# A change to a kernel

A Trainium2 kernel in Tile for eight cores. Each change is traced through the code before it is run; then its result is given, and at the end why.

## The inputs

From the reference program:

~~~python
D_MODEL = 1024
BATCH = 1
SEQ = 512
DEPTH = 2
CHUNK = 64
N_MIXERS = 2
POOL_WINDOWS = (2, 4, 8, 16)
N_POOL_GROUPS = len(POOL_WINDOWS)
POOL_GROUP_DIM = D_MODEL // N_POOL_GROUPS
CONV_WIDTH = 3
D_FF = ((8 * D_MODEL // 3 + 255) // 256) * 256
N_SUB = 3
N_MOD = 3
RMS_EPS = 1e-6
N_POOL_LAYERS = (DEPTH + 1) // 2
N_CONV_LAYERS = DEPTH // 2
DEPTH_2 = 1
D_MIX = D_MODEL
SB_HEADS = 8
SB_HEAD_DIM = 64
D_SB = SB_HEADS * SB_HEAD_DIM
D_RG = D_MIX - D_SB
RG_BLOCKS = 8
RG_BLOCK_DIM = D_RG // RG_BLOCKS
CONV_WIDTH_2 = 4
RG_C = 8.0
D_IN_PROJ = 3 * D_SB + 2 * D_RG
Q_BLOCK = 128
PEER_HEADS = 8
PEER_N_KEYS = 128
PEER_N_EXPERTS = PEER_N_KEYS * PEER_N_KEYS
PEER_D_KEY = 256
PEER_HALF = PEER_D_KEY // 2
PEER_TOPK = 16
TOKEN_CHUNK = 128
EPS = 1e-6
_drawn_inputs = setup_float32
def setup_float32(seed=0):
    out = dict(first_inputs(seed))
    for name, value in second_inputs(seed + 1).items():
        if name != "x":
            out[name + "_2"] = value
    return out
def setup_float32(seed=0):
    import zlib
    import numpy as np
    out = dict(_drawn_inputs(seed))
    spreads = {}
    factors = {'q_norm_2': 5.19,
     'k_norm_2': 5.398,
     'rg_b_a_2': 32.041,
     'rg_b_x_2': 8.0,
     'out_norm_sb_2': 9.241,
     'out_norm_rg_2': 9.088,
     'norm_ffn_2': 9.897}
    for name, (base, spread) in spreads.items():
        noise = np.random.default_rng([zlib.crc32(name.encode()), seed]).standard_normal(out[name].shape)
        drawn = base * np.exp(spread * noise) if base else spread * noise
        out[name] = __import__('jax').numpy.asarray(drawn.astype(out[name].dtype))
    for name, factor in factors.items():
        out[name] = (out[name] * factor).astype(out[name].dtype)
    return out
def setup_inputs():
    return {k: jnp.asarray(v).astype(jnp.bfloat16) for k, v in setup_float32(0).items()}
~~~

## The kernel

This version passes the check below. Parts that the changes do not touch are left out, as marked.

~~~python
import numpy as np
import concourse.bass as bass
import concourse.tile as tile
from concourse import mybir
BF = mybir.dt.bfloat16
F16 = mybir.dt.float16
F32 = mybir.dt.float32
I32 = mybir.dt.int32
U32 = mybir.dt.uint32
A = mybir.AluOpType
AF = mybir.ActivationFunctionType
AX = mybir.AxisListType
G8 = [list(range(8))]
ALL = ("core_a", "core_b", "hbm")
EPS = 1e-6
FW = (128, 128, 96)
def D(name, ap):
    pass
def input_shard_spec():
    return {
        "ffn_w_out": (None, None, ALL, None),
        "conv_w_out": (None, ALL, None),
# ... lines 23 to 30 left out
        "peer_u_2": (None, ALL, None),
        "peer_v_2": (None, ALL, None),
    }
def bc(ap, pos, shape):
    return ap.unsqueeze(pos).to_broadcast(shape)
def kernel(tc, ins, outs):
    nc = tc.nc
    out = outs[0]
    V, S, P, T, Q = nc.vector, nc.scalar, nc.gpsimd, nc.tensor, nc.sync
    pid = nc.partition_id()
    from contextlib import ExitStack
    with ExitStack() as es:
        cp = es.enter_context(tc.sbuf_pool(name="const", bufs=1))
        ps = es.enter_context(tc.psum_pool(name="ps", bufs=2))
# ... lines 45 to 50 left out
        def mm(shape=(128, 512), dt=F32, tag="mm", bufs=5):
            return ps.tile(list(shape), dt, name="ps_" + tag, tag=tag, bufs=bufs)
        def st(shape, dt=F32):
            return mm(shape, dt, tag="st", bufs=2)
        def sb(shape, dt, tag, bufs=2):
            return pools[0].tile(list(shape), dt, name=tag, tag=tag, bufs=bufs)
        def x8(shape, dt, name):
            return early.tile(list(shape), dt, name=name, tag="x8", bufs=4)
        def x4(shape, dt, name):
            return pools[0].tile(list(shape), dt, name=name, tag="x4", bufs=5)
        def one(shape, dt, name, pool=None):
            return (pool or cp).tile(list(shape), dt, name=name, tag=name, bufs=1)
        ME = mybir.EngineType
        prow = one([56, 128], BF, "prow")
        Q.dma_start(out=prow[0:8, :], in_=ins["c"][0].rearrange("(k p) -> k p", p=128))
        S.dma_start(out=prow[8:56, :], in_=ins["norm_g"][:, :, :].rearrange("l s (k p) -> (l s k) p", p=128))
        ada_t = {}
        def hold(dma, gate_):
            if gate_ is not None:
                tc.add_manual_dep(
                    dma.ins, gate_.ins.name,
                    mybir.DependencyInfo(mybir.DependencyClass.Sync, mybir.DependencyReason.DATA), reason="load window",
                )
        def load_ada(l, u, gate_=None, parts=1):
            t = wp.tile([128, 8, 384], BF, name="ada", tag="ada", bufs=3)
            n = 8 // parts
            for i in range(parts):
                hold(
                    Q.dma_start(
                        out=t[:, i * n : i * n + n, :],
# ... lines 81 to 89 left out
        for b in range(4):
            (S if b % 2 else Q).dma_start(out=xn[:, b, :], in_=xsrc[:, b, :])
        load_ada(0, 0, None, 2)
        brow = one([72, 2, 128], BF, "brow")
        S.dma_start(out=brow[:], in_=ins["ada_b"][:, :].rearrange("l (c p) -> c l p", p=128))
        win_t, wout_t = {}, {}
        def load_win(l, i, gate_=None, parts=1):
            w = wp.tile([128, 8, 2, 352], BF, name="win", tag="win", bufs=2)
            n = 8 // parts
            for j in range(parts):
                for h in range(2):
                    hold(
                        Q.dma_start(
                            out=w[:, j * n : j * n + n, h, :],
# ... lines 104 to 110 left out
        def load_wout(l, i, gate_=None):
            o = wp.tile([128, 3, 1024], BF, name="wout", tag="wout", bufs=2)
            hold(Q.dma_start(out=o[:, 0:2, :], in_=ins["ffn_w_out"][l, i, 0:256, :].rearrange("(f p) d -> p f d", p=128)), gate_)
            hold(Q.dma_start(out=o[0:96, 2, :], in_=ins["ffn_w_out"][l, i, 256:352, :]), gate_)
            wout_t[(l, i)] = o
        xo = early.tile([96, 1024], BF, name="xo", tag="xo", bufs=1)
        poolw = one([128, 4, 2, 256], BF, "poolw", wp)
        def load_first(g_):
            load_win(0, 0, g_, 2)
            for s in range(2):
                halo = (pid * 32 + 496) % 512 if s == 0 else pid * 32 + 240
                hold(Q.dma_start(out=xo[s * 48 : s * 48 + 16, :], in_=ins["x"][0, bass.ds(halo, 16), :]), g_)
                hold(Q.dma_start(out=xo[s * 48 + 16 : s * 48 + 48, :], in_=ins["x"][0, bass.ds(pid * 32 + s * 256, 32), :]), g_)
            load_wout(0, 0, g_)
            load_ada(0, 1, g_)
            load_ada(0, 2, g_)
            hold(Q.dma_start(out=poolw[:], in_=ins["pool_w"][0].rearrange("g (k p) n -> p g k n", p=128)), g_)
        inv = np.zeros((8, 2 * 4 * 32 + 1), np.float32)
        for c in range(8):
# ... lines 130 to 137 left out
        PROW = 56
# ... lines 139 to 147 left out
            def dup(r0, n, src):
                P.dma_start(
                    out=prow1[r0 : r0 + n, :].rearrange("r (h c) -> r h c", h=2), in_=src.unsqueeze(1).to_broadcast([n, 2, 64]),
                )
# ... lines 152 to 172 left out
        P.iota(posS[:], [[1, 50]], base=1, channel_multiplier=0, allow_small_or_imprecise_dtypes=True)
        prm = one([128, 109], F32, "prm")
        cond = one([128, 8], F16, "cond")
        bias = one([128, 2, 72], F32, "bias")
        def ada_mm(l, u, dst):
            p_ = st([128, 3])
            for m in range(3):
                for k in range(8):
                    T.matmul(
                        p_[:, m : m + 1], ada_t[(l, u)][:, k, m * 128 : m * 128 + 128], cond[:, k : k + 1],
                        start=k == 0, stop=k == 7,
                    )
            return V.tensor_copy(dst, p_[:])
        def xchg(dst, src, stream=None, **pat):
            with tc.collective(replica_groups=G8, shared_outs=[dst], sems=1, stream=stream) as cc:
                inc = cc.remote_dma_broadcast_einops(dst, src, remote_sem=cc.sems[0], **pat)
                cc.wait_inc(cc.sems[0], inc, acquire=[dst])
        s1, sh, gate = {}, {}, {}
        def finish_mod(l, u, raw):
# ... lines 192 to 195 left out
            g0 = 8 + (l * 3 + u) * 8
            V.scalar_tensor_tensor(a_[:], mf[:, 8:16], 1.0, prm[:, g0 : g0 + 8], A.add, A.mult)
            g_ = one([128, 8], F32, f"gt{l}{u}")
            if u == 1:
                if l == 0:
                    V.tensor_tensor(g_[:], mf[:, 16:24], prm[:, 56:64], A.mult)
                else:
                    V.tensor_copy(g_[:], mf[:, 16:24])
            else:
                V.tensor_scalar_mul(g_[:], mf[:, 16:24], 0.5)
            s1[(l, u)], sh[(l, u)], gate[(l, u)] = a_, mf[:, 0:8], g_
        RS = 0.375
        def rsqrt(dst, src, scale, shape, tag, eps=EPS, alloc=sb):
            v = alloc(shape, F32, tag + "v")
            t = alloc(shape, F32, tag + "t")
            y = alloc(shape, F32, tag + "y")
            V.tensor_scalar(v[:], src, scale, eps, A.mult, A.add)
            V.tensor_scalar(y[:].bitcast(I32), v[:].bitcast(I32), -0.5, float(0x5F3759DF), A.mult, A.add)
            V.tensor_tensor(t[:], y[:], y[:], A.mult)
            V.tensor_tensor(t[:], t[:], v[:], A.mult)
            V.scalar_tensor_tensor(t[:], t[:], -10.0 / 3.0, t[:], A.add, A.mult)
            return V.scalar_tensor_tensor(dst, t[:], 5.0, y[:], A.add, A.mult)
# ... lines 218 to 221 left out
        S.activation(cond[:], prT_ps[:, 0:8], AF.Silu)
        V.tensor_copy(prm[:, 0:56], prT_ps[:])
        ssq = one([128, 4], F32, "ssq")
        for b in range(4):
            scr = early.tile([128, 1024], BF, name="scr", tag="scr", bufs=2)
            if b % 2:
                S.activation(scr[:], xn[:, b, :], AF.Square, accum_out=ssq[:, b : b + 1])
            else:
                V.scalar_tensor_tensor(scr[:], xn[:, b, :], 1.0, xn[:, b, :], A.mult, A.mult, accum_out=ssq[:, b : b + 1])
        m0s = one([128, 3], F32, "m0s")
# ... lines 232 to 238 left out
        for b in range(4):
            if b % 2:
                V.tensor_scalar(xh[:, b, :], xn[:, b, :], rs0[:, b : b + 1], RS, A.mult, A.mult)
            else:
                V.tensor_scalar(xh[:, b, :], xn[:, b, :], rs0[:, b : b + 1], RS, A.mult, A.mult)
        bps = st([128, 2, 72], BF)
# ... lines 245 to 249 left out
        for k in range(8):
# ... lines 251 to 253 left out
            if k % 2:
                S.activation(hm0[:, k, :], tp[:], AF.Identity, scale=s1[(0, 0)][:, k : k + 1], bias=sh[(0, 0)][:, k : k + 1])
            else:
                V.tensor_scalar(hm0[:, k, :], tp[:], s1[(0, 0)][:, k : k + 1], sh[(0, 0)][:, k : k + 1], A.mult, A.add)
        xs = []
# ... lines 259 to 265 left out
        def load_conv(g_):
            for j in range(3):
                hold(
                    Q.dma_start(
                        out=convw[:, :, j, :],
                        in_=ins["conv_w_in"][0, :, bass.ds(pid * 128 + j * 1024, 128)].rearrange("(k p) n -> p k n", p=128),
                    ),
                    g_,
                )
            hold(Q.dma_start(out=convo[:], in_=ins["conv_w_out"][0]), g_)
        def load_proj(g_, js):
            for j in js:
                hold(
                    Q.dma_start(
                        out=projw[:, :, j, :],
                        in_=ins["w_in_2"][0, :, bass.ds(pid * 64 + j * 512, 64)].rearrange("(k p) n -> p k n", p=128),
                    ),
                    g_,
                )
        def load_rg(g_):
            hold(Q.dma_start(out=rgw[:, 0, :], in_=ins["rg_w_a_2"][0, 0]), g_)
            hold(Q.dma_start(out=rgw[:, 1, :], in_=ins["rg_w_x_2"][0, 0]), g_)
        def load_skn(g_):
            hold(Q.dma_start(out=skn[:], in_=ins["peer_sub_keys_2"][0, bass.ds(pid, 1)].rearrange("h t n k -> n (h t) k")), g_)
        def evac_gate(dst, src, g, n):
            LASTP[0] = S.activation(dst, src, AF.Copy, scale=g)
        XO = [xs[s][:, :, 16:48] for s in range(2)]
        ST = ["A", "B"]
        LASTP = [None]
        LASTR = [None]
        hall = [None, None]
        part = [None, None]
        def send_h(s, h):
            r = x4([128, 8, 8, 32], F16, "hall")
            xchg(r[:].rearrange("p r k j -> p r (k j)"), h[:].rearrange("p k j -> p (k j)"), ST[s], repeat="R p f -> S p R f")
            hall[s] = r
        def send_part(s, pt, w):
            r = (x8 if w > 256 else x4)([128, 8, w], F16, "recv")
            xchg(r[:], pt[:].rearrange("p r k j -> p r (k j)"), ST[s], rearrange="R p S f -> S p R f")
            part[s] = r
        def c_ffn(s, l, i, u):
            rhs = (lambda k: hm0[:, k, s * 256 : s * 256 + 256]) if (l, i) == (0, 0) else (lambda k: hall_s[:, :, k, :])
            hall_s = hall[s]
            w = win_t[(l, i)]
            g = sb([128, 3, 256], F16, "g")
            for f, fw in enumerate(FW):
                pp_ = []
                for h in range(2):
# ... lines 314 to 317 left out
                    if h == 0:
                        sl = sb([128, 256], F32, "sl")
                        S.activation(sl[0:fw, :], p_[0:fw, :], AF.Silu)
                    else:
                        V.tensor_tensor(g[0:fw, f, :], sl[0:fw, :], p_[0:fw, :], A.mult)
                    yield
            wide = (l, i) == (0, 0)
            pt = x8([128, 8, 8, 48], F16, "part48") if wide else x4([128, 8, 8, 32], F16, "part")
            if wide:
                parts48[s] = pt
            w = wout_t[(l, i)]
            for dp in range(4):
# ... lines 330 to 336 left out
                for e in range(2):
                    dk = dp * 2 + e
                    dst = pt[:, :, dk, 16:48] if wide else pt[:, :, dk, :]
                    evac_gate(dst, p_[:, e, :].rearrange("p (r j) -> p r j", j=32), gate[(l, u)][:, dk : dk + 1], dk)
                if wide and dp % 2:
                    ks = slice(dp * 2 - 2, dp * 2 + 2)
                    V.tensor_copy(pt[:, 1:8, ks, 0:16], pt[:, 0:7, ks, 32:48])
                    if s == 0:
                        V.memset(pt[:, 0, ks, 0:16], 0.0)
                    else:
                        V.tensor_copy(pt[:, 0, ks, 0:16], parts48[0][:, 7, ks, 32:48])
                if dp == 3:
                    send_part(s, pt, 384 if wide else 256)
                yield
        uu = [sb([128, 258], F16, f"u{s}", 1) for s in range(2)]
        def c_conv(s):
            hs_ = hall[s]
            ps_ = {}
            for j in (1, 2, 0):
# ... lines 356 to 361 left out
                elif j == 2:
                    if s == 0:
                        V.memset(uu[0][:, 0:2], 0.0)
                    else:
                        V.tensor_copy(uu[1][:, 0:2], uu[0][:, 256:258])
                    V.tensor_tensor(uu[s][:, 2:258], cg[:], ps_[2][:], A.mult)
                else:
                    bg = sb([128, 256], F32, "bg")
                    S.activation(bg[:], ps_[0][:], AF.Copy)
# ... lines 371 to 388 left out
        def stat(x, tw, tag):
            sq = sb([128, 8, tw], BF, "sq" + tag)
            S.activation(sq[:], x, AF.Square)
            return sq
        def norm_mod(x, tw, a_, b_, dst, tag, sq=None, alloc=sb):
            sh_ = [128, 8, tw]
            y = alloc(sh_, F32, "y" + tag)
            P.tensor_tensor(y[:], x, bc(a_, 2, sh_), A.mult)
            if sq is None:
                sq = stat(x, tw, tag)
            p_ = st([128, tw])
            for k in range(8):
                T.matmul(p_[:], onesb[:], sq[:, k, :], start=k == 0, stop=k == 7)
            r = alloc([128, tw], F32, "rstd" + tag)
            rsqrt(r[:], p_[:], 1.0 / 1024, [128, tw], "rn" + tag, alloc=alloc)
            if b_ is None:
                return V.scalar_tensor_tensor(dst, y[:], RS, bc(r[:], 1, sh_), A.mult, A.mult)
            V.scalar_tensor_tensor(y[:], y[:], RS, bc(r[:], 1, sh_), A.mult, A.mult)
            return V.tensor_tensor(dst, y[:], bc(b_, 2, sh_), A.add)
        def reduce_(s, x, n, loads):
            p_ = st([128, 8, n // 8])
            for r in range(8):
                T.matmul(p_[:].rearrange("p k j -> p (k j)"), idf[:], part[s][:, r, :], start=r == 0, stop=r == 7)
            g_ = V.tensor_tensor(x, p_[:], x, A.add)
            LASTR[0] = g_
            for f in loads:
                f(g_)
        parts48 = [None, None]
        def h_pool(s, loads=()):
            x = xs[s]
            reduce_(s, x[:], 384, loads)
            sq = stat(x[:], 48, "p")
            yield
            h = sb([128, 8, 48], F16, "hp")
            norm_mod(x[:], 48, s1[(0, 1)][:], sh[(0, 1)], h[:], "p", sq)
            if s == 0:
                V.tensor_scalar_mul(h[:, :, 0:16], h[:, :, 0:16], invt[:, 256:257])
            c2 = sb([128, 8, 48], F16, "c2", 1)
            V.tensor_tensor(c2[:, 2:8, 1:48], h[:, 2:8, 1:48], h[:, 2:8, 0:47], A.add)
            c4_ = sb([128, 8, 48], F16, "c4", 2)
            V.tensor_tensor(c4_[:, 2:8, 3:48], c2[:, 2:8, 3:48], c2[:, 2:8, 1:46], A.add)
            yield
            p_ = st([128, 8, 32])
            q_ = mm([128, 8, 32])
            for g in range(4):
                for o in range(2):
                    for k in range(2):
                        T.matmul(
                            q_[:, g * 2 + o, :], poolw[:, g, k, o * 128 : o * 128 + 128], h[:, g * 2 + k, 16:48],
                            start=k == 0, stop=k == 1,
                        )
            mx = sb([128, 8, 32], F32, "mx")
            V.tensor_tensor(mx[:], q_[:], bc(gate[(0, 1)][:], 2, [128, 8, 32]), A.mult)
            V.tensor_tensor(XO[s], XO[s], mx[:], A.subtract)
            for g, sft in enumerate(((0, 1), (0,), (0, 4), (0, 4, 8, 12))):
                for o in range(2):
                    for k in range(2):
                        for n, j in enumerate(sft):
                            src = h if g == 0 else c4_
                            T.matmul(
                                p_[:, g * 2 + o, :], poolw[:, g, k, o * 128 : o * 128 + 128], src[:, g * 2 + k, 16 - j : 48 - j],
                                start=k == 0 and n == 0, stop=k == 1 and n == len(sft) - 1,
                            )
            V.tensor_tensor(mx[:], p_[:], ivg[:, s], A.mult)
            V.tensor_tensor(XO[s], XO[s], mx[:], A.add)
            sq = stat(XO[s], 32, "a")
            yield
            hn = sb([128, 8, 32], F16, "hown")
            g_ = norm_mod(XO[s], 32, s1[(0, 2)][:], sh[(0, 2)], hn[:], "a", sq)
            send_h(s, hn)
            if s == 0:
                load_ada(1, 2, g_)
                load_conv(g_)
            else:
                load_wout(1, 0, g_)
            yield
        def h_norm(s, l, u, loads=(), after=()):
            reduce_(s, XO[s], 256, loads)
            sq = stat(XO[s], 32, "a")
            yield
            hn = sb([128, 8, 32], F16, "hown")
            g_ = norm_mod(XO[s], 32, s1[(l, u)][:], sh[(l, u)], hn[:], "a", sq)
            send_h(s, hn)
            for f in after:
                f(g_)
            yield
        LASTH = [None]
        def h_last(s, loads=()):
            reduce_(s, XO[s], 256, loads)
            sq = stat(XO[s], 32, "a")
            yield
            xo1 = x1[:, :, s * 32 : s * 32 + 32]
            norm_mod(XO[s], 32, prm[:, 64:72], None, xo1, "a", sq)
            sq = stat(xo1, 32, "a")
            yield
            hn = sb([128, 8, 32], F16, "hown")
            LASTH[0] = norm_mod(xo1, 32, prm[:, 72:80], None, hn[:], "a", sq)
            send_h(s, hn)
            yield
        def weave(comp, *events):
            events = sorted(events, key=lambda e: e[0])
            n = 0
            for _ in comp:
                n += 1
                while events and events[0][0] <= n:
                    for f in events.pop(0)[1:]:
                        f() if callable(f) else next(f)
            for e in events:
                for f in e[1:]:
                    f() if callable(f) else next(f)
        def warm(n):
            w_ = ps.tile([128, 512], F32, name="warm", tag="warm", bufs=1)
            for _ in range(n):
                T.matmul(w_[:], onesb[:], hm0w[:], start=True, stop=True)
        def step(gen, n=1):
            for _ in range(n):
                next(gen)
        mods = {}
        def mods_send(name, subs):
            ms = one([128, 3 * len(subs)], F32, name + "s")
            mr = one([128, 8, 3 * len(subs)], F32, name + "r")
            for n, (l, u) in enumerate(subs):
                ada_mm(l, u, ms[:, n * 3 : n * 3 + 3])
            xchg(mr[:], ms[:], "M", repeat="R p m -> S p R m")
            mods[name] = (mr, subs)
        def mods_done(name):
            mr, subs = mods[name]
            for n, (l, u) in enumerate(subs):
                finish_mod(l, u, mr[:, :, n * 3 : n * 3 + 3])
        def own_x():
            for q in range(2):
                xp = st([128, 4, 96], BF)
                for k in range(4):
                    T.transpose(xp[:, k, :], xo[:, (q * 4 + k) * 128 : (q * 4 + k) * 128 + 128], idb[0:96, 0:96])
                for s in range(2):
                    V.tensor_copy(xs[s][:, q * 4 : q * 4 + 4, :], xp[:, :, s * 48 : s * 48 + 48])
        def params():
            prT2 = st([128, 53], BF)
            T.transpose(prT2[:], prow1[:], idb[0:53, 0:53])
            V.tensor_copy(prm[:, 56:109], prT2[:])
        ivg = one([128, 2, 8, 32], F32, "ivg", early)
        def mods_pool():
            mods_done("mA")
            for s in range(2):
                iv = invt[:, s * 128 : s * 128 + 128].rearrange("p (g j) -> p g j", g=4)
                V.tensor_tensor(
                    ivg[:, s].rearrange("p (g o) j -> p g o j", o=2), bc(iv, 2, [128, 4, 2, 32]),
                    bc(gate[(0, 1)][:].rearrange("p (g o) -> p g o", o=2), 3, [128, 4, 2, 32]), A.mult,
                )
        diag3 = one([128, 3, 128], F16, "diag3")
        def diags():
            for j in range(3):
                V.tensor_scalar_mul(diag3[:, j, :], idf[:], prm[:, 96 + j : 97 + j])
        c4 = one([128, 2], F32, "c4")
        lam = one([128, 4], F32, "lam")
        def softplus():
            S.preload_act_table_set("natural_log_exp_and_others")
            S.activation(lam[:, 0:1], prm[:, 106:107], AF.Abs)
            S.activation(lam[:, 1:2], lam[:, 0:1], AF.Exp, scale=-1.0)
            S.activation(lam[:, 2:3], lam[:, 1:2], AF.Ln, bias=1.0)
            S.preload_act_table_set("silu_and_others")
            V.tensor_scalar(lam[:, 3:4], prm[:, 106:107], -1.0, 0.0, A.mult, A.max)
            V.tensor_tensor(lam[:, 0:1], lam[:, 3:4], lam[:, 2:3], A.add)
            V.tensor_scalar_mul(c4[:, 0:1], lam[:, 0:1], 4.0)
            V.tensor_scalar_mul(c4[:, 1:2], lam[:, 0:1], -4.0)
        x1 = one([128, 8, 64], F32, "x1")
        pA = h_pool(0, [lambda g: load_ada(1, 1, g)])
        pB = h_pool(1)
        weave(c_ffn(0, 0, 0, 0), (2, params), (4, own_x), (7, lambda: mods_send("mA", [(0, 1), (0, 2)])))
        g0 = LASTP[0]
        load_win(0, 1, g0, 2)
        load_wout(0, 1, g0)
        load_ada(1, 0, g0)
        weave(c_ffn(1, 0, 0, 0), (1, mods_pool), (4, pA), (6, pA))
        step(pA)
        warm(6)
        step(pB)
        step(pA)
        warm(4)
        step(pB)
        warm(4)
        diags()
# ... lines 571 to 573 left out
        def mt(shape, dt, name, bufs=1):
            return mixw.tile(list(shape), dt, name=name, tag=name, bufs=bufs)
        hqa = mt([128, 2, 8, 8, 32], F16, "hqa")
        hq = mt([128, 2, 8, 32], F16, "hq")
        vh = mt([128, 4, 64], F16, "vh")
        qT = mt([64, 512], F16, "qT")
        kT = mt([64, 512], F16, "kT")
        xr = mt([64, 515], F16, "xr")
        o_all = mt([128, 512], F16, "o_all")
        hst = mt([64, 2, 256], F32, "hst")
        diag4 = one([64, 4, 64], F16, "diag4")
        hb = one([128, 2], F32, "hb")
# ... lines 586 to 589 left out
        def load_wout2(g_, hh):
            for c2 in range(2):
                hold(
                    Q.dma_start(
                        out=wout2[hh * 64 : hh * 64 + 64, c2 * 4 : c2 * 4 + 4, :],
                        in_=ins["w_out_2"][0, hh * 512 + c2 * 256 : hh * 512 + c2 * 256 + 256, :].rearrange("(c p) d -> p c d", p=64),
                    ),
                    g_,
                )
        def mix_consts():
            V.tensor_scalar(mneg[:], iota_i[:], iota_p[:, 0:1], -1e30, A.is_ge, A.mult)
            V.memset(blk[:], 0.0)
            V.memset(blk[0:64, 0:64], 1.0)
            V.memset(blk[64:128, 64:128], 1.0)
            V.memset(xr[:, 0:3], 0.0)
            V.tensor_scalar_mul(hb[:], prm[:, 104:106], 0.5)
            for j in range(4):
                V.tensor_scalar_mul(diag4[:, j, :], idf[0:64, 0:64], prm[0:64, 99 + j : 100 + j])
            V.tensor_scalar_mul(qn8[0:64], prm[0:64, 107:108], 0.125 * RS)
            V.tensor_scalar_mul(qn8[64:128], prm[64:128, 108:109], RS)
        def mixer(s):
            h2 = hall[s]
            tk = slice(s * 256, s * 256 + 256)
            W = [64, 256]
            h2c = mt([128, 8, 256], F16, "h2c")
# ... lines 615 to 636 left out
            rk = mt([128, 256], F32, "rk")
            rsqrt(rk[:], pst[:], 1.0 / 64, [128, 256], "rk", alloc=lambda a, b, c: mt(a, b, c + "_"))
            V.scalar_tensor_tensor(qT[:, tk], pq[0:64, :], qn8[0:64, 0:1], rk[0:64, :], A.mult, A.mult)
            V.scalar_tensor_tensor(kT[:, tk], pq[64:128, :], qn8[64:128, 0:1], rk[64:128, :], A.mult, A.mult)
            xch = mt(W, F16, "xch")
            S.activation(xch[:], xcp[:], AF.Identity, bias=prm[0:64, 103:104])
            S.activation(vh[:, s * 2 : s * 2 + 2, :], pv[:], AF.Copy)
            yield
# ... lines 645 to 662 left out
            P.tensor_tensor(ig[:], ig[:], xch[:], A.mult)
            es_ = mt(W, F32, "l1")
            y_ = mt(W, F32, "l2")
            yield
            oms, pps = {}, {}
            for qb in (s * 2 + 1, s * 2):
                n = (qb + 1) * 128
                z = mm([128, 512])
                T.matmul(z[:, 0:n], qT[:, qb * 128 : qb * 128 + 128], kT[:, 0:n], start=True, stop=False, skip_group_check=True)
                T.matmul(z[:, n - 128 : n], idb[:], mneg[:], start=False, stop=True, skip_group_check=True)
                om = mt([128, 513], F32, "om", 2)
                S.activation(om[:, 0:n], z[:, 0:n], AF.Tanh, scale=0.5)
                oms[qb] = om
            gt = ga
            S.activation(gt[:], ga[:], AF.Tanh, scale=0.7978845608028654)
            V.scalar_tensor_tensor(t2[:], qa[:], 1.0, t2[:], A.add, A.mult)
            V.tensor_scalar(y_[:].bitcast(I32), t2[:].bitcast(I32), -0.5, float(0x5F3759DF), A.mult, A.add)
            V.tensor_tensor(es_[:], y_[:], y_[:], A.mult)
            V.tensor_tensor(es_[:], es_[:], t2[:], A.mult)
            yield
            for qb in (s * 2 + 1, s * 2):
                n = (qb + 1) * 128
                pp_ = oms[qb]
                V.memset(pp_[:, n : n + 1], 1.0)
                V.tensor_scalar(pp_[:, 0:n], pp_[:, 0:n], -0.5, 0.5, A.mult, A.add)
                V.tensor_tensor_scan(pp_[:, 0:n][:, ::-1], pp_[:, 0:n][:, ::-1], pp_[:, 0:n][:, ::-1], 1.0, A.mult, A.bypass)
                wh = mt([128, 512], F16, "wh", 2)
                V.tensor_tensor(wh[:, 0:n], pp_[:, 1 : n + 1], pp_[:, 0:n], A.subtract)
                pps[qb] = wh
            P.tensor_tensor(gt[:], gt[:], gx[:], A.mult)
            P.tensor_tensor(gt[:], gt[:], gx[:], A.add)
            V.scalar_tensor_tensor(es_[:], es_[:], -10.0 / 3.0, es_[:], A.add, A.mult)
            V.scalar_tensor_tensor(es_[:], es_[:], 5.0, y_[:], A.add, A.mult)
            V.tensor_tensor(es_[:], es_[:], t2[:], A.mult)
            V.scalar_tensor_tensor(es_[:], es_[:], 0.5 * RS, ig[:], A.mult, A.mult)
            yield
            wTs = {}
            for qb in (s * 2 + 1, s * 2):
                tp = mm([128, 512], F16)
                for kb in range(qb + 1):
                    T.transpose(tp[:, kb * 128 : kb * 128 + 128], pps[qb][:, kb * 128 : kb * 128 + 128], idf[:])
                wTs[qb] = mt([128, 512], F16, "wT", 2)
                S.activation(wTs[qb][:, 0 : (qb + 1) * 128], tp[:, 0 : (qb + 1) * 128], AF.Copy)
            yield
            for qb in (s * 2 + 1, s * 2):
                op = st([64, 128])
                for kb in range(qb + 1):
                    T.matmul(op[:], vh[:, kb, :], wTs[qb][:, kb * 128 : kb * 128 + 128], start=kb == 0, stop=kb == qb)
                S.activation(o_all[0:64, qb * 128 : qb * 128 + 128], op[:], AF.Copy)
            init = 0.0 if s == 0 else hst[:, 0, 255:256]
            V.tensor_tensor_scan(hst[:, s, :], ea[:], es_[:], init, A.mult, A.add)
            V.scalar_tensor_tensor(o_all[64:128, tk], hst[:, s, :], 0.5, gt[:], A.mult, A.mult)
            mr = mt([128, 8, 32], F16, "mixs", 2)
            xchg(mr[:], o_all[:, tk].rearrange("p (S j) -> p S j", j=32), ST[s], rearrange="R p S j -> S p R j")
            yield
            SH = [128, 8, 32]
            sqm = mt(SH, BF, "sqm")
            S.activation(sqm[:], mr[:], AF.Square)
            ym = mt(SH, F32, "ym")
            P.tensor_tensor(ym[:], mr[:], bc(prm[:, 88:96], 2, SH), A.mult)
            p_ = st([128, 32])
            for k in range(8):
                T.matmul(p_[:], blk[:], sqm[:, k, :], start=k == 0, stop=k == 7)
            rm = mt([128, 32], F32, "rm")
            rsqrt(rm[:], p_[:], 1.0 / 512, [128, 32], "rm", alloc=lambda a, b, c: mt(a, b, c + "_"))
            mixh = mt(SH, F16, "mixh")
            V.scalar_tensor_tensor(mixh[:], ym[:], RS, bc(rm[:], 1, SH), A.mult, A.mult)
            yield
            p_ = st(SH)
            for dk in range(8):
                for c in range(8):
                    T.matmul(p_[:, dk, :], wout2[:, c, dk * 128 : dk * 128 + 128], mixh[:, c, :], start=c == 0, stop=c == 7)
            xo1 = x1[:, :, s * 32 : s * 32 + 32]
            V.tensor_tensor(xo1, p_[:], xo1, A.add)
            sq = mt(SH, BF, "sqm")
            S.activation(sq[:], xo1, AF.Square)
            yield
            norm_mod(xo1, 32, prm[:, 80:88], None, hq[:, s], "q", sq, alloc=lambda a, b, c: mt(a, b, c + "_"))
            xchg(
                hqa[:, s].rearrange("p r k j -> p r (k j)"), hq[:, s].rearrange("p k j -> p (k j)"), ST[s], repeat="R p f -> S p R f",
            )
            yield
        a1 = h_norm(0, 1, 0, [lambda g: load_win(1, 0, g, 2)])
        weave(
            c_ffn(0, 0, 1, 2), (1, pB), (3, pB), (5, lambda: mods_send("mB", [(1, 0)])), (9, lambda: mods_done("mB")),
        )
        weave(c_ffn(1, 0, 1, 2), (4, a1), (6, a1), (7, lambda: mods_send("mC", [(1, 1), (1, 2)])))
        mods_done("mC")
        b1 = h_norm(1, 1, 0, (), [lambda g: load_wout(1, 1, g)])
        a2 = h_norm(0, 1, 1, [lambda g: load_win(1, 1, g, 2)])
        weave(c_ffn(0, 1, 0, 0), (4, b1), (6, b1))
        weave(c_ffn(1, 1, 0, 0), (4, a2), (6, a2))
        b2 = h_norm(1, 1, 1, [lambda g: load_proj(g, (0, 1, 2, 3, 4))])
        a3 = h_norm(0, 1, 2, [load_rg, load_skn])
        weave(c_conv(0), (3, b2), (4, b2))
        warm(16)
        weave(c_conv(1), (3, a3), (4, a3))
        warm(10)
        b3 = h_norm(1, 1, 2, [lambda g: load_wout2(g, 0)])
        a4 = h_last(0)
        weave(c_ffn(0, 1, 1, 2), (2, b3), (4, b3))
        weave(c_ffn(1, 1, 1, 2), (1, mix_consts), (4, a4), (6, a4), (9, a4))
        es2.close()
        peer1 = es.enter_context(tc.sbuf_pool(name="peer1", bufs=1))
        wq = peer1.tile([128, 8, 256], BF, name="wq")
        def w8(shape, dt, name):
            return peer1.tile(list(shape), dt, name=name, tag="w8", bufs=4)
        def uv(shape, name):
            return peer1.tile(list(shape), BF, name=name, tag="uv", bufs=19)
        uT, vt = {}, {}
        P2 = {}
        def pt_(shape, dt, name, bufs=1):
            return P2["pool"].tile(list(shape), dt, name=name, tag=name, bufs=bufs)
        un4 = [w8([128, 4, 1024], BF, "un") for _ in range(4)]
        def load_un(g_, js):
            for j in js:
                hold(Q.dma_start(out=un4[j // 4][:, j % 4, :], in_=ins["peer_u_2"][0, j * 128 : j * 128 + 128, :]), g_)
        def load_wq(g_):
            hold(
                Q.dma_start(
                    out=wq[:], in_=ins["peer_w_query_2"][0, :, bass.ds(pid, 1), :].rearrange("(k p) h n -> p k (h n)", p=128),
                ),
                g_,
            )
        skT = peer1.tile([128, 2, 128], BF, name="skT")
        def sk_trans():
            tp = st([128, 2, 128], BF)
            for j in range(2):
                T.transpose(tp[:, j, :], skn[:, j, :], idb[:])
            V.tensor_copy(skT[:], tp[:])
        def topk(s):
# ... lines 794 to 834 left out
            SEG = [(0, 16, 0), (1, 8, 16), (2, 5, 24), (3, 4, 29), (4, 3, 33)]
# ... lines 836 to 843 left out
            SC = [128, 2, 50]
# ... lines 845 to 896 left out
            V.tensor_scalar(dec[:, 1, :], exi[:, 1, :], 16383, 7, A.bitwise_and, A.logical_shift_right)
            V.tensor_single_scalar(dec[:, 2, :], exi[:, 1, :], 127, A.bitwise_and)
            dcf = pt_([128, 3, 32], F16, "dcf")
            V.tensor_scalar_mul(dcf[:, 0, :], dec[:, 0, :], 1.0 / 131071)
            V.tensor_copy(dcf[:, 1:3, :], dec[:, 1:3, :])
            tp = st([16, 3, 256], F16)
            for n in range(3):
                for b in range(2):
                    T.transpose(tp[:, n, b * 128 : b * 128 + 128], dcf[:, n, b * 16 : b * 16 + 16], idf[:])
            pr16 = pt_([16, 3, 256], F16, "pr16")
            V.tensor_copy(pr16[:], tp[:])
            prh = pt_([128, 3, 32], F16, "prh")
            xchg(prh[:], pr16[:], ST[s], rearrange="R k n (S t) -> S (R k) n t")
            yield
            Gs = pt_([128, 8, 16, 32], F16, "Gs")
            Gv = Gs[:].rearrange("p s i t -> p (s i) t")
            OH = [128, 128, 8]
            ohs = {}
            def onehots(c8):
                ob = pt_(OH, F16, "ob", 2)
                oa = pt_(OH, F16, "oa", 2)
                col = slice(c8 * 8, c8 * 8 + 8)
                V.tensor_tensor(oa[:], iota8[:], bc(prh[:, 1, col], 1, OH), A.is_equal)
                (P if c8 % 2 else V).tensor_tensor(oa[:], oa[:], bc(prh[:, 0, col], 1, OH), A.mult)
                V.tensor_tensor(ob[:], iota8[:], bc(prh[:, 2, col], 1, OH), A.is_equal)
                ohs[c8] = (oa, ob)
            yield
            onehots(0)
            for c8 in range(4):
                yield
                if c8 < 3:
                    onehots(c8 + 1)
                oa, ob = ohs[c8]
                for t4 in range(2):
                    yield
                    gp = mm([128, 4, 128])
                    for q in range(4):
                        T.matmul(gp[:, q, :], ob[:, :, t4 * 4 + q], oa[:, :, t4 * 4 + q], start=True, stop=True)
                    t0 = c8 * 8 + t4 * 4
                    S.activation(Gv[:, :, t0 : t0 + 4], gp[:].rearrange("p t i -> p i t"), AF.Copy)
            Gr[s] = w8([128, 8, 16, 32], F16, "Gr")
            xchg(
                Gr[s][:].rearrange("p r i t -> p r (i t)"), Gs[:].rearrange("p s i t -> p s (i t)"), ST[s], rearrange="R p S f -> S p R f",
            )
            yield
        Gr = [None, None]
        def u_trans(i):
            tp = mm([128, 8, 128], BF)
            for k in range(8):
                T.transpose(tp[:, k, :], un4[i // 4][:, i % 4, k * 128 : k * 128 + 128], idb[:])
            uT[i] = uv([128, 8, 128], "uT")
            if i not in (1, 2, 3):
                S.activation(uT[i][:], tp[:], AF.Copy)
            else:
                V.tensor_copy(uT[i][:], tp[:])
        def u_act(i, s):
            p_ = mm([128, 256])
            for k in range(8):
                T.matmul(p_[:], uT[i][:, k, :], hqa[:, s, :, k, :], start=k == 0, stop=k == 7)
            S.activation(act[:, i, s * 256 : s * 256 + 256], p_[:], AF.Gelu_apprx_tanh)
        def gmul(s):
            for q in range(4):
                a_ = act[:, q * 4 : q * 4 + 4, s * 256 : s * 256 + 256].rearrange("p i (r t) -> p i r t", t=32)
                (V if q else P).tensor_tensor(a_, a_, Gr[s][:, :, q * 4 : q * 4 + 4, :].rearrange("p r i t -> p i r t"), A.mult)
        yrs = {}
        def v_phase(s):
            for hf in range(2):
                yp = w8([128, 8, 4, 32], F16, "yp")
                for d4 in range(4):
                    dk = hf * 4 + d4
                    p_ = mm([128, 256])
                    for n, i in enumerate((4, 5, 6, 7, 8, 9, 10, 11, 12, 13, 14, 15, 0, 1, 2, 3)):
                        T.matmul(
                            p_[:], vt[i][:, dk * 128 : dk * 128 + 128], act[:, i, s * 256 : s * 256 + 256], start=n == 0, stop=n == 15,
                        )
                    (V.tensor_copy if d4 % 2 else S.copy)(yp[:, :, d4, :], p_[:].rearrange("p (r t) -> p r t", t=32))
                    if d4 == 3:
                        yrs[s, hf] = w8([128, 8, 128], F16, "yr")
                        xchg(
                            yrs[s, hf][:], yp[:].rearrange("p s k t -> p s (k t)"), ST[(s * 2 + hf) % 2], rearrange="R p S f -> S p R f",
                        )
                    yield
        def final(s, hf):
            sm = mm([128, 4, 32])
            for r in range(8):
                T.matmul(sm[:].rearrange("p k t -> p (k t)"), idf[:], yrs[s, hf][:, r, :], start=r == 0, stop=r == 7)
            yb = pt_([128, 4, 32], BF, "yb", 2)
            V.tensor_tensor(yb[:], sm[:], x1[:, hf * 4 : hf * 4 + 4, s * 32 : s * 32 + 32], A.add)
            yo = pt_([128, 128], BF, "yo", 2)
            fo = mm([128, 128], BF)
            for q in range(4):
                T.transpose(fo[q * 32 : q * 32 + 32, :], yb[:, q, :], idb[:], tile_position=(0, q * 32))
            V.tensor_copy(yo[:], fo[:])
            fin = w8([128, 8, 128], BF, "fin")
            xchg(fin[:], yo[:], ST[(s * 2 + hf) % 2], repeat="R p f -> S p R f")
            for q in range(4):
                d0 = (hf * 4 + q) * 128
                (Q if q % 2 else S).dma_start(
                    out=out[0, s * 256 : s * 256 + 256, d0 : d0 + 128].rearrange("(r j) d -> j r d", j=32),
                    in_=fin[q * 32 : q * 32 + 32, :, :],
                )
        def fill(gen, n):
            for _ in range(n):
                next(gen, None)
        b4 = h_last(1, [lambda g: load_wout2(g, 1)])
        mA, mB = mixer(0), mixer(1)
        S.preload_act_table_set("exp_and_others")
        load_un(LASTH[0], range(4))
        warm(6)
        step(mA, 3)
        step(b4)
        load_un(LASTR[0], range(4, 10))
        step(mA, 2)
        u_trans(0)
        step(mA, 2)
        step(b4)
        u_trans(1)
        step(b4)
        load_wq(LASTH[0])
        load_un(LASTH[0], range(10, 16))
        es1.close()
        P2["pool"] = es.enter_context(tc.sbuf_pool(name="peer2", bufs=1))
        act = pt_([128, 16, 512], F16, "act")
        iota8 = pt_([128, 128, 8], F16, "iota8")
        P.tensor_copy(iota8[:], bc(iota_i[:], 2, [128, 128, 8]))
        sk_trans()
        u_trans(2)
        step(mA)
        warm(2)
        step(mA)
        u_trans(3)
        step(mA)
        step(mB, 3)
        S.preload_act_table_set("gelu_apprx_tanh_and_others")
        u_trans(4)
        tA, tB = topk(0), topk(1)
        fill(tA, 2)
        step(mB)
        fill(tA, 1)
        step(mB)
        def uA(a, b):
            for i in range(a, b):
                u_act(i, 0)
        uA(0, 1)
        step(mB)
        u_trans(5)
        uA(1, 2)
        step(mB)
        fill(tA, 2)
        u_trans(6)
        u_trans(7)
        uA(2, 4)
        step(mB)
        fill(tA, 1)
        u_trans(8)
        uA(4, 5)
        step(mB)
        fill(tA, 2)
        u_trans(9)
        uA(5, 6)
        step(mB)
        fill(tA, 1)
        u_trans(10)
        uA(6, 7)
        fill(tA, 1)
        u_trans(11)
        uA(7, 8)
        u_trans(12)
        uA(8, 9)
        fill(tA, 2)
        u_trans(13)
        u_trans(14)
        uA(9, 12)
        fill(tB, 2)
        fill(tA, 1)
        u_trans(15)
        uA(12, 13)
        fill(tB, 1)
        uA(13, 16)
        fill(tA, 1)
        for i in range(16):
            u_act(i, 1)
            vt[i] = uv([128, 1024], "vt")
            Q.dma_start(out=vt[i][:], in_=ins["peer_v_2"][0, i * 128 : i * 128 + 128, :])
            fill(tA, 1)
            if i < 13:
                fill(tB, 1)
        fill(tA, 40)
        vA, vB = v_phase(0), v_phase(1)
        gmul(0)
        step(vA, 2)
        for _ in range(6):
            fill(tB, 3)
            step(vA)
        fill(tB, 40)
        gmul(1)
        step(vB, 2)
        final(0, 0)
        step(vB, 2)
        final(0, 1)
        step(vB, 4)
        final(1, 0)
        warm(6)
        final(1, 1)
        man.close()
~~~

## The check

Each version is built for the chip and then run in the instruction-level simulator with its race detector on. The run must end, and the outputs must be finite and agree with the reference within bounds. A version can fail by a data race, a semaphore race, a deadlock, NaN or inf, wrong values, a read of memory that it has not written, or a refusal by the build. The simulator fills memory that was never written with NaN and refuses most reads of bytes that still belong to an earlier tile. Tile gives a tile its slot at its first write; tiles of one tag take their slots in the order in which the code first writes them, while other ready work may be reordered; a deadlock over slots is found when the kernel is built. The race detector takes semaphore waits and drains, with what follows from them, as order. Queue order serves between TensorE's matmuls and transposes, except in the row-tile case below; on another engine it does not order a compute instruction's write after an earlier compute instruction's read, whatever the distance. It also counts as data races, when nothing orders them, two engines on one PSUM bank and 32-partition quadrant, reads included; two matmuls from different row tiles of one tiling mode into one bank and quadrant; and two Pool instructions in which different Q7 cores both read or both write the same 16 partitions, the cores being counted from each operand's start partition. A wait on an engine's compute instruction covers its earlier compute instructions. Most reads of SBUF or PSUM bytes last written under another tensor's name are refused, padding included.

## Change 1, to the kernel above

~~~diff
--- before.py
+++ after.py
@@ -472,7 +472,7 @@
             for f in after:
                 f(g_)
             yield
-        LASTH = [None]
+        LASTH, LASTQ, LASTO = [None], [None], [None]
         def h_last(s, loads=()):
             reduce_(s, XO[s], 256, loads)
             sq = stat(XO[s], 32, "a")
@@ -711,7 +711,7 @@
                 S.activation(o_all[0:64, qb * 128 : qb * 128 + 128], op[:], AF.Copy)
             init = 0.0 if s == 0 else hst[:, 0, 255:256]
             V.tensor_tensor_scan(hst[:, s, :], ea[:], es_[:], init, A.mult, A.add)
-            V.scalar_tensor_tensor(o_all[64:128, tk], hst[:, s, :], 0.5, gt[:], A.mult, A.mult)
+            LASTO[0] = V.scalar_tensor_tensor(o_all[64:128, tk], hst[:, s, :], 0.5, gt[:], A.mult, A.mult)
             mr = mt([128, 8, 32], F16, "mixs", 2)
             xchg(mr[:], o_all[:, tk].rearrange("p (S j) -> p S j", j=32), ST[s], rearrange="R p S j -> S p R j")
             yield
@@ -737,7 +737,7 @@
             sq = mt(SH, BF, "sqm")
             S.activation(sq[:], xo1, AF.Square)
             yield
-            norm_mod(xo1, 32, prm[:, 80:88], None, hq[:, s], "q", sq, alloc=lambda a, b, c: mt(a, b, c + "_"))
+            LASTQ[0] = norm_mod(xo1, 32, prm[:, 80:88], None, hq[:, s], "q", sq, alloc=lambda a, b, c: mt(a, b, c + "_"))
             xchg(
                 hqa[:, s].rearrange("p r k j -> p r (k j)"), hq[:, s].rearrange("p k j -> p (k j)"), ST[s], repeat="R p f -> S p R f",
             )
@@ -945,7 +945,7 @@
             for k in range(8):
                 T.transpose(tp[:, k, :], un4[i // 4][:, i % 4, k * 128 : k * 128 + 128], idb[:])
             uT[i] = uv([128, 8, 128], "uT")
-            if i not in (1, 2, 3):
+            if i != 3:
                 S.activation(uT[i][:], tp[:], AF.Copy)
             else:
                 V.tensor_copy(uT[i][:], tp[:])
@@ -1005,79 +1005,82 @@
         warm(6)
         step(mA, 3)
         step(b4)
-        load_un(LASTR[0], range(4, 10))
+        load_un(LASTR[0], range(4, 8))
         step(mA, 2)
         u_trans(0)
         step(mA, 2)
+        load_un(LASTO[0], range(8, 13))
         step(b4)
         u_trans(1)
+        sk_trans()
+        u_trans(2)
         step(b4)
         load_wq(LASTH[0])
-        load_un(LASTH[0], range(10, 16))
+        load_un(LASTH[0], range(13, 16))
         es1.close()
         P2["pool"] = es.enter_context(tc.sbuf_pool(name="peer2", bufs=1))
         act = pt_([128, 16, 512], F16, "act")
         iota8 = pt_([128, 128, 8], F16, "iota8")
         P.tensor_copy(iota8[:], bc(iota_i[:], 2, [128, 128, 8]))
-        sk_trans()
-        u_trans(2)
         step(mA)
         warm(2)
         step(mA)
         u_trans(3)
         step(mA)
         step(mB, 3)
-        S.preload_act_table_set("gelu_apprx_tanh_and_others")
-        u_trans(4)
         tA, tB = topk(0), topk(1)
         fill(tA, 2)
         step(mB)
+        S.preload_act_table_set("gelu_apprx_tanh_and_others")
         fill(tA, 1)
         step(mB)
         def uA(a, b):
             for i in range(a, b):
                 u_act(i, 0)
-        uA(0, 1)
+        u_trans(4)
+        uA(0, 2)
         step(mB)
         u_trans(5)
-        uA(1, 2)
+        uA(2, 3)
         step(mB)
-        fill(tA, 2)
+        fill(tA, 3)
+        uA(3, 4)
         u_trans(6)
-        u_trans(7)
-        uA(2, 4)
-        step(mB)
-        fill(tA, 1)
-        u_trans(8)
         uA(4, 5)
         step(mB)
         fill(tA, 2)
-        u_trans(9)
+        u_trans(7)
         uA(5, 6)
         step(mB)
+        u_trans(8)
+        uA(6, 7)
+        step(mB)
         fill(tA, 1)
+        u_trans(9)
         u_trans(10)
-        uA(6, 7)
+        uA(7, 9)
         fill(tA, 1)
         u_trans(11)
-        uA(7, 8)
+        uA(9, 10)
+        fill(tA, 2)
+        fill(tB, 2)
         u_trans(12)
-        uA(8, 9)
-        fill(tA, 2)
         u_trans(13)
+        uA(10, 12)
+        fill(tB, 1)
         u_trans(14)
-        uA(9, 12)
-        fill(tB, 2)
         fill(tA, 1)
         u_trans(15)
-        uA(12, 13)
-        fill(tB, 1)
-        uA(13, 16)
+        fill(tB, 3)
         fill(tA, 1)
+        uA(12, 16)
         for i in range(16):
             u_act(i, 1)
             vt[i] = uv([128, 1024], "vt")
-            Q.dma_start(out=vt[i][:], in_=ins["peer_v_2"][0, i * 128 : i * 128 + 128, :])
+            hold(
+                Q.dma_start(out=vt[i][:], in_=ins["peer_v_2"][0, i * 128 : i * 128 + 128, :]),
+                LASTQ[0] if i < 3 else None,
+            )
             fill(tA, 1)
             if i < 13:
                 fill(tB, 1)
~~~

### Trace

1. Diff in order.
 - LASTQ and LASTO are added as one-entry lists beside LASTH.
 - `LASTO[0]` records the VectorE write of `o_all[64:128, tk]`; `LASTQ[0]` records `norm_mod`'s last write into `hq[:, s]`.
 - `u_trans`: i = 1, 2 now leave PSUM (tag mm) through ScalarE, and only 3 uses VectorE.
 - `load_un` is split into 0-3, 4-7 (LASTR), 8-12 (LASTO), 13-15 (LASTH), touching tag w8.
 - `sk_trans` (tag st, `skT`) and `u_trans(2)` move above `es1.close()`.
 - The gelu table preload moves later; `u_trans`, `uA`, `fill(tA)`, `fill(tB)`, `step(mB)` are re-interleaved.
 - vt loads 0-2 (tag uv) are held on `LASTQ[0]`.

2. Are the handles set before use? The printed mixer has nine yields: after `vh`, after `y_`, after `es_*t2`, after the `0.5 * RS` product, after wT, after the mixs exchange, after mixh, after `sqm`, after the hqa exchange. mA is stepped 3+2+2+1+1+1 = 10 times with a `next` that has no default, so at least one yield lies in the left-out lines, all before the mixs exchange. With ten in all, the exchange belongs to step 7. `load_un(LASTO[0], range(8, 13))` stands after 3+2+2 = 7 steps, so LASTO holds mixer(0)'s instruction. Had it been None, `hold` would skip the edge, and no data order rests on it.

3. mB steps: 3, then one each after `fill(tA, 2)`, `fill(tA, 1)`, `uA(0, 2)`, `uA(2, 3)`, `uA(4, 5)`, `uA(5, 6)`, `uA(6, 7)`: ten, as before. LASTQ is therefore mixer(1)'s when the vt loop runs. `norm_mod` with `b_ is None` returns the `scalar_tensor_tensor`, an object with `.ins`, as LASTH already uses.

4. Can a held DMA close a cycle on the sync queue? The 8-12 loads wait for a VectorE write of mixer(0), which needs qT, kT, ga, ea and hst, none of them fed by un, wq or vt. LASTR at its use is set by b4's first step (`LASTR[0] = g_` in `reduce_`). The vt hold points at a VectorE write older in the code. Every edge runs from older work to a newer load.

5. un4 coverage: 0..3, 4..7, 8..12, 13..15 name all 16 once. Index `j // 4` gives un4[3] for 12 to 15, so two batches share that tile but write different `j % 4` rows. First writes go un4[0], [1], [2], [3], in tag order, into four fresh w8 slots. Each transpose reads its row after its load in the code: `u_trans(2)` needs row 2, from the first batch.

6. Does `sk_trans` read or write a wrong pool by moving? `skT` is `peer1.tile`, created before the call. `skn` is loaded by `load_skn` in a3's `reduce_`, long before. The move is to an earlier place, so closing es1 cannot cut the lifetime of skn. Its st tile [128,2,128] BF is 512 bytes per partition, one bank, freed by the copy to skT. `h_last` and mixer steps 8-9 take and release their st tiles inside one segment, so none is pinned around it.

7. ScalarE copy for i = 1, 2: source PSUM bf16 [128,8,128] = 2048 bytes, one bank; destination SBUF bf16. The Trainium skill's PSUM page allows ScalarE reads of any dtype at an element-aligned address. Legal.

8. Does each `u_act(i, 0)` have uT[i]? Run: T0, T1, T2, T3, T4, act 0-1; T5, act 2; act 3; T6, act 4; T7, act 5; T8, act 6; T9, T10, act 7-8; T11, act 9; T12, T13, act 10-11; T14, T15, act 12-15. All 16 occur once, each after its transpose. `hqa[:, 0]` is received in mA's step 10, before. `act` is created before the first `u_act`.

9. uv slots: 16 uT, then vt[0..2] take slots 17-19, and vt[3] needs uT[0]. Its last reader is `u_act(0, 1)`, emitted in trip 0. Last trip: vt[15] needs uT[12], last read in trip 12. Closed.

10. The topk generators share bufs=1 tags, so the lag between them matters. Before the loop tA has had 2+1+3+2+1+1+2+1+1 = 14 (old also 14); tB has had 2+1+3 = 6 (old 3). In the loop tA leads by 8 instead of 11. Let H be the yields before the prh exchange; they are in left-out lines, so H is unknown. prh is sent in step H+1, the last `onehots(3)` falls in H+10, gp tiles come in H+5, 6, 8, 9, 11, 12, 14, 15, and the Gr exchange in H+15.

11. Question: does B's prh precede A's last prh read and cycle? When B does H+1, A has done H+9. B's write waits for A's `onehots(3)`, coded in the next trip. That needs oa/ob slots from A's `onehots(1)`, freed by gp of A at H+8 and H+9. B's first oa comes at H+3, when A is at H+11, so tag order puts A's oa first. No cycle.

12. Question: Gs? B's first Gv write is at H+5, with A at H+13; A's Gs is read in H+15. B's gp tiles of H+5 and H+6 can sit in mm until A's exchange. Code order: B1, a `u_act` tile, A7, B2, another `u_act` tile, A8. Two of five banks are pinned; A7, A8 and `u_act` circulate through three, and their evacuations do not need B's. A's Gr takes un4's slot, all of un4 being read before the loop. Acyclic, and if H is large B reaches this only after `fill(tA, 40)`.

13. w8 after that: Gr1 may come about one vA step earlier. Even ordered Gr0, Gr1, yp, yr, the next yp takes Gr0's slot after `gmul(0)`, and the next yr takes the first yp's. For vB, yr00, yr01, Gr1 and one yp make four; then `final(0, 0)` frees yr00. Fits.

14. In the hidden part of topk B now runs three steps nearer to A (6 against 13, before A's 14th). The deciding lines for its bufs=1 tags are left out; nothing printed shows an inversion.

15. The table preload: mixer tanh at mB steps 4-5 now sits before the gelu preload. The ScalarE page says the back end puts a load before every activation that needs one, so placement costs time only.

16. Weighing: the handles are set, loads cover all rows, uT precedes each use, and slots free in order. The riskiest new access is B's early Gs write, closed by A's Gr exchange, which needs only free mm banks. The remainder is the unseen topk interleave. The forecast is a pass.

Verdict before the run: it passes the check (chance of passing: 80 in 100).

### Result

The version deadlocked.

~~~text
concourse.bass_interp.DeadlockException: Deadlock detected!
Tile Gs_3608 (needed by I-3672, InstActivation from kernel.py::936) is waiting for a slot of tag 'Gs' (without tag= or offset=, a tile's tag is its name) of pool 'peer2' (bufs=1); all of that tag's slots are held by Gs_3330.
Tile ps_mm_3709 (needed by I-3710, InstMatmult from kernel.py::934) is waiting for a slot of tag 'mm' of pool 'ps' (bufs=5); all of that tag's slots are held by ps_mm_3667, ps_mm_3673, ps_mm_3685, ps_mm_3691, ps_mm_3697.
Tile oa_3721 (needed by I-3722, InstTensorTensor from kernel.py::919) is waiting for a slot of tag 'oa' (without tag= or offset=, a tile's tag is its name) of pool 'peer2' (bufs=2); all of that tag's slots are held by oa_3604, oa_3651.
If the tiles on a line above must be live at the same time, raise bufs= for their tag or give some of them another tag.
Core 0, ins I-3682, InstActivation from kernel.py::956 deadlocked waiting for instruction I-3672, InstActivation from kernel.py::936 to start in instruction I-3682
Core 0, ins I-3690, InstActivation from kernel.py::936 deadlocked waiting for instruction I-3682, InstActivation from kernel.py::956 to start in instruction I-3690
Core 0, ins I-3696, InstActivation from kernel.py::936 deadlocked waiting for instruction I-3690, InstActivation from kernel.py::936 to start in instruction I-3696
Core 0, ins I-3706, InstActivation from kernel.py::956 deadlocked waiting for instruction I-3696, InstActivation from kernel.py::936 to start in instruction I-3706
Core 0, ins I-3711, InstMatmult from kernel.py::934 deadlocked waiting for instruction I-3710, InstMatmult from kernel.py::934 to start in instruction I-3711
Core 0, ins I-3712, InstMatmult from kernel.py::934 deadlocked waiting for instruction I-3711, InstMatmult from kernel.py::934 to start in instruction I-3712
Core 0, ins I-3713, InstMatmult from kernel.py::934 deadlocked waiting for instruction I-3710, InstMatmu
~~~

## Trying a fix

The message, cut at its end, contradicts step 12. I-3672, line 936, is B's first `Gv` copy; its tile Gs_3608 waits for A's Gs_3330. The ScalarE copies start in code order: I-3682 (`u_act`) behind I-3672, I-3690 (A's seventh) behind I-3682, then I-3696 and I-3706. So ps_mm_3667, 3673, 3685, 3691 and 3697 hold all five banks, and A's eighth tile, ps_mm_3709, gets none; `xchg`, which would free Gs_3330, follows it. oa_3721 is a follower. B copies first in step H+5, A exchanges in H+15; A goes first in a trip, so the lead must be at least 10. Before the loop it was 14 - 3 = 11; the added `fill(tB, 3)` makes it 14 - 6 = 8. A repair can restore the lead. Dropping that call does so without a second 8 KiB `Gs`, whose room rests on left-out lines.

~~~diff
--- before.py
+++ after.py
@@ -1072,5 +1072,4 @@
         fill(tA, 1)
         u_trans(15)
-        fill(tB, 3)
         fill(tA, 1)
         uA(12, 16)
~~~

tA enters the loop with 14 steps and tB with 3, so B's first `Gv` copy in H+5 comes after A's exchange; no copy of A's stands behind it on ScalarE. Inside the loop the order equals that of the passing kernel, and no tile or byte is added. B's third step still precedes A's thirteenth, but the failing build got past that. The remaining risk is a race or a later slot wait that the deadlock hid. Chance of passing: 88 in 100.

The patched version passed the check.

The patched version passed, so a lead of 11 steps closes the deadlock, and the deadlock hid no fault in the rest of the change. Restoring the lead is one repair, not the only conceivable one; a second `Gs` slot was not tried. It was not run on a chip. The patch cures the fault for the check and gives up one part of the change: the three extra tB steps before the loop. The new holds, load batches and `u_trans` order stay. The run does not show that 10 would do. No other printed place needs mending.

## Why change 1 failed

The deciding rule is that where the ScalarE copies start in code order, as here, a copy waiting for its slot is not passed by later copies on that engine; that order comes from the message. The tag `Gs` has one slot and the ScalarE copies start in code order, so A's last `Gv` copy must come in the code before B's first `Gv` write. The starting kernel has the same `Gs` lines, protected only by the lag that its fill counts gave.

On a chip. The build stops while the instructions are being ordered, so no program exists and nothing reaches a chip.

The trace in hindsight. Step 12 went wrong. It listed the right tiles, then closed with "Two of five banks are pinned; A7, A8 and `u_act` circulate through three, and their evacuations do not need B's." Data needs and banks were checked, but not the order of these copies, which all share ScalarE. That ready work may be reordered is no promise that it will be. Spare banks would not have helped, since A's exchange needs copies standing behind B's.

The printed sign was the lag. Step 10 computed 8 but did not set it against the need for at least 10. Step 16 repeats the error in "which needs only free mm banks". The fill counts, 14 for tA and 6 against 3 for tB, are right; the patched version passed with 14 and 3.

Step 15 has a harmless slip: only mB's fourth step comes before the gelu preload, its fifth comes after, and both printed `AF.Tanh` uses lie in one step of the mixer, not in two.

To carry over. When a change alters the lag between two generators that share a bufs=1 tag, check that the second one's first write comes in the code after the last use by the first. If it does not, list what the first still has to issue on the engine that would be waiting for the slot.
